# A change to a kernel

A Trainium2 kernel in Tile. Each change is traced through the code before it is run; then its result is given, and at the end why.

## The inputs

From the reference program:

~~~python
D_MODEL = 1024
BATCH = 1
SEQ = 1024
DEPTH = 1
HEAD_DIM = 64
NSA_HEADS = 8
NSA_KV = 2
NSA_REP = NSA_HEADS // NSA_KV
RWKV_HEADS = 8
NSA_WIDTH = NSA_HEADS * HEAD_DIM
RWKV_WIDTH = RWKV_HEADS * HEAD_DIM
MIX_WIDTH = NSA_WIDTH + RWKV_WIDTH
KV_WIDTH = NSA_KV * HEAD_DIM
ROPE_DIM = HEAD_DIM // 4
ROPE_THETA = 500000.0
CMP_BLOCK = 32
CMP_STRIDE = 16
CMP_HIDDEN = 256
SEL_BLOCK = 64
SEL_TOPK = 8
WINDOW = 512
Q_BLOCK = 128
DECAY_RANK = 64
ICLR_RANK = 64
RWKV_SHIFT_WIDTH = 3 * RWKV_WIDTH + DECAY_RANK + ICLR_RANK
IN_SIZES = (NSA_WIDTH, KV_WIDTH, KV_WIDTH, KV_WIDTH, KV_WIDTH, KV_WIDTH, KV_WIDTH,
            3 * NSA_HEADS, NSA_WIDTH, RWKV_SHIFT_WIDTH, RWKV_WIDTH)
IN_WIDTH = sum(IN_SIZES)
SCALE = HEAD_DIM ** -0.5
RMS_EPS = 1e-6
GN_EPS = 64e-5
NEG_INF = -1e30
FORCE_BONUS = 1e3
kernel_name = "hymba_nsa_rwkv7_hybrid"
_drawn_inputs = setup_inputs
def setup_inputs(seed: int = 0) -> dict:
    key = jax.random.key(seed)
    ks = jax.random.split(key, 24)
    f32 = jnp.float32
    def nrm(k, shape, scale):
        return jax.random.normal(k, shape, f32) * scale
    L = DEPTH
    return {
        "x": nrm(ks[0], (BATCH, SEQ, D_MODEL), 1.0),
        "norm_g": 1.0 + nrm(ks[1], (L, D_MODEL), 0.05),
        "w_in": nrm(ks[2], (L, D_MODEL, IN_WIDTH), D_MODEL ** -0.5),
        "cmp_pos_k": nrm(ks[3], (L, CMP_BLOCK, HEAD_DIM), 0.1),
        "cmp_w1_k": nrm(ks[4], (L, CMP_BLOCK * HEAD_DIM, CMP_HIDDEN), (CMP_BLOCK * HEAD_DIM) ** -0.5),
        "cmp_w2_k": nrm(ks[5], (L, CMP_HIDDEN, HEAD_DIM), CMP_HIDDEN ** -0.5),
        "cmp_pos_v": nrm(ks[6], (L, CMP_BLOCK, HEAD_DIM), 0.1),
        "cmp_w1_v": nrm(ks[7], (L, CMP_BLOCK * HEAD_DIM, CMP_HIDDEN), (CMP_BLOCK * HEAD_DIM) ** -0.5),
        "cmp_w2_v": nrm(ks[8], (L, CMP_HIDDEN, HEAD_DIM), CMP_HIDDEN ** -0.5),
        "shift_mu": jax.random.uniform(ks[9], (L, RWKV_SHIFT_WIDTH), f32),
        "decay_w0": jax.random.uniform(ks[10], (L, RWKV_WIDTH), f32, -4.0, 1.0),
        "decay_up": nrm(ks[11], (L, DECAY_RANK, RWKV_WIDTH), 0.1 * DECAY_RANK ** -0.5),
        "iclr_a0": nrm(ks[12], (L, RWKV_WIDTH), 0.5),
        "iclr_up": nrm(ks[13], (L, ICLR_RANK, RWKV_WIDTH), 0.5 * ICLR_RANK ** -0.5),
        "k_k": 0.85 + nrm(ks[14], (L, RWKV_WIDTH), 0.05),
        "k_a": 1.0 + nrm(ks[15], (L, RWKV_WIDTH), 0.05),
        "r_k": nrm(ks[16], (L, RWKV_WIDTH), 0.1),
        "gn_w": 1.0 + nrm(ks[17], (L, RWKV_WIDTH), 0.05),
        "gn_b": nrm(ks[18], (L, RWKV_WIDTH), 0.02),
        "w_out": nrm(ks[19], (L, MIX_WIDTH, D_MODEL), MIX_WIDTH ** -0.5),
        "final_g": 1.0 + nrm(ks[20], (D_MODEL,), 0.05),
    }
def setup_inputs(seed=0):
    import zlib
    import numpy as np
    out = dict(_drawn_inputs(seed))
    spreads = {}
    factors = {'cmp_pos_k': 8.0,
     'cmp_w1_k': 3.713,
     'cmp_w2_k': 3.753,
     'cmp_pos_v': 6.011,
     'decay_up': 8.0,
     'k_k': 6.378,
     'k_a': 2.952,
     'gn_w': 3.099,
     'gn_b': 7.681}
    for name, (base, spread) in spreads.items():
        noise = np.random.default_rng([zlib.crc32(name.encode()), seed]).standard_normal(out[name].shape)
        drawn = base * np.exp(spread * noise) if base else spread * noise
        out[name] = __import__('jax').numpy.asarray(drawn.astype(out[name].dtype))
    for name, factor in factors.items():
        out[name] = (out[name] * factor).astype(out[name].dtype)
    return out
~~~

## The kernel

This version passes the check below. Parts that the changes do not touch are left out, as marked.

~~~python
import math
from contextlib import ExitStack
import numpy as np
import concourse.bass as bass
import concourse.tile as tile
from concourse import mybir
from concourse.masks import make_identity
FT = mybir.dt.float32
FR = mybir.dt.float32r
BF = mybir.dt.bfloat16
I32 = mybir.dt.int32
AF = mybir.ActivationFunctionType
OP = mybir.AluOpType
AX = mybir.AxisListType
PSUM = bass.MemoryType.PSUM
DRAM = bass.MemoryType.DRAM
S = 1024
D = 1024
NEG = -1e30
C_Q, C_KC, C_VC, C_KS, C_VS, C_KW, C_VW, C_GL, C_GN, C_R = (
    0, 512, 640, 768, 896, 1024, 1152, 1280, 1304, 1816)
C_K, C_V, C_WD, C_GR = 2328, 2840, 3352, 3480
DECAY = math.exp(-0.5)
def shape_constants():
# ... lines 25 to 27 left out
    half = 8
# ... lines 29 to 57 left out
    aug = np.zeros((2, 40, S), f32)
# ... lines 59 to 63 left out
def trunk_kernel(ctx, tc, x, norm_g, w_in, cmp_pos_k, cmp_w1_k, cmp_w2_k, cmp_pos_v, cmp_w1_v,
                 cmp_w2_v, shift_mu, decay_w0, decay_up, iclr_a0, iclr_up, k_k, k_a, r_k, gn_w,
                 gn_b, w_out, final_g, rope, misc, late, aug, out, dbg=None):
    nc = tc.nc
    V, A, G, T = nc.vector, nc.scalar, nc.gpsimd, nc.tensor
    def plain(a):
        return a.bitcast(FT) if a.dtype == FR else a
    def dma(o, i):
        return nc.sync.dma_start(plain(o), plain(i))
# ... lines 73 to 75 left out
    def pool(stack, name, side=None, space=None, bufs=1):
        kw = dict(name=name, bufs=bufs, reuse_waits="tile")
        if side:
            kw["side"] = side
        if space:
            kw["space"] = space
        return stack.enter_context(tc.tile_pool(**kw))
    const = ctx.enter_context(tc.tile_pool(name="const", bufs=1, side="left"))
    small = ctx.enter_context(tc.tile_pool(name="small", bufs=2, side="left"))
    dram = ctx.enter_context(tc.tile_pool(name="dram", bufs=1, space=DRAM))
# ... lines 86 to 88 left out
    def psJ(name="pj"):
        return jps.tile([128, 512], FT, tag="J", name=name, bufs=2)
    def st(dt=FT, name="st"):
        return pj.tile([128, 512], dt, tag="st", name=name, bufs=3)
    def mm(o, l, r, start=True, stop=True):
# ... lines 94 to 99 stand in the diff
    pair01 = pj.tile([128, 128], BF, name="pair01")
    rst = pj.tile([128, 512], BF, name="rst")
    G.memset(rst, 1.0)
    G.memset(rst.rearrange("p (c t) -> p c t", t=64)[:, :, 0:1], 0.0)
    cols = const.tile([128, 80], FT, name="cols")
# ... lines 105 to 132 left out
    def hw0(f):
        return dv[:, 13 + f:14 + f]
    def ha0(f):
        return dv[:, 17 + f:18 + f]
    def kkc(f):
        return cols[:, 21 + f:22 + f]
    def ka1(f):
        return dv[:, 21 + f:22 + f]
    def ka2(f):
        return dv[:, 25 + f:26 + f]
    def rkc(f):
        return cols[:, 29 + f:30 + f]
    def gnw(f):
        return cols[:, 33 + f:34 + f]
    def gnb(f):
        return cols[:, 37 + f:38 + f]
    def rsqrt(pool, v, n, tag, wide=None):
# ... lines 150 to 152 left out
        V.tensor_scalar(ii, v.bitcast(I32), 1, None, op0=OP.arith_shift_right)
# ... lines 154 to 157 left out
        for i in range(3):
# ... lines 159 to 164 left out
                V.scalar_tensor_tensor(y, a, 1.5, y, op0=OP.add, op1=OP.mult)
            else:
                V.scalar_tensor_tensor(wide, a.unsqueeze(2).to_broadcast([128, n, 64]), 1.5,
                                       y.unsqueeze(2).to_broadcast([128, n, 64]),
                                       op0=OP.add, op1=OP.mult)
# ... lines 170 to 175 stand in the diff
    dKL = [dram.tile([128, S], FR, name=f"dKL{b}") for b in range(2)]
    dKC = [dram.tile([128, S], FT, name=f"dKC{b}") for b in range(2)]
    dKF = [dram.tile([128, S], FT, name=f"dKF{b}") for b in range(2)]
    dV = dram.tile([2, S, 128], FT, name="dV")
# ... lines 180 to 185 stand in the diff
    wv = w_in.rearrange("l (k p) c -> p (l k) c", p=128)
    gt = const.tile([128, 8, 24], FT, name="gt")
    def start_stage():
        sp = pool(start_stack, "start", "right")
        sps = pool(start_stack, "startps", "right", PSUM)
        gb = sp.tile([128, D], FT, name="gb")
        xr = x.rearrange("b (n p) d -> (b n) p d", p=128)
        xts = [sp.tile([128, D], FT, name=f"x{t}") for t in range(8)]
        for c in (slice(0, 512), slice(512, D)):
            dma(xts[0][:, c], xr[0][:, c])
        dma(gb, norm_g.to_broadcast([128, D]))
# ... lines 197 to 218 left out
        for t in range(8):
            xt = xts[t]
# ... lines 221 to 232 left out
            half, o = t // 4, slice((t % 4) * 128, (t % 4) * 128 + 128)
# ... lines 234 to 236 left out
            pv = p.rearrange("p (k t) -> p k t", t=128)
            A.activation(hh[half][:, :, o], pv, AF.Copy)
            V.tensor_tensor(hl[half][:, :, o], pv, hh[half][:, :, o].bitcast(FT), op=OP.subtract)
        for t in range(8):
            half, o = t // 4, slice((t % 4) * 128, (t % 4) * 128 + 128)
# ... lines 242 to 244 left out
            p = psJ("pv")
            for k in range(8):
                a, b = hh[half][:, k, o], hl[half][:, k, o]
                mm(p[:, :280], a, wh[k], start=(k == 0), stop=False)
                mm(p[:, :280], b, wh[k], start=False, stop=False)
                mm(p[:, :280], a, wl[k], start=False, stop=(k == 7))
            vs_ = st()
            A.activation(vs_[:, 0:256], p[:, 0:256], AF.Copy)
            dma(dV[:, t * 128:t * 128 + 128, :].rearrange("b t c -> t b c"),
                vs_[:, 0:256].rearrange("p (b c) -> p b c", b=2))
            A.activation(gt[:, t, :], p[:, 256:280], AF.Tanh, scale=0.5)
        V.tensor_scalar(gt, gt, 0.5, 0.5, op0=OP.mult, op1=OP.add)
        up = sp.tile([128, 3, 512], FR, name="up")
        for i in range(2):
            A.activation(up[:, i, :], ups[i], AF.Copy)
# ... lines 260 to 265 stand in the diff
        for src, n, dst in pieces:
            dma(raw[:, :, dst:dst + n], wv[:, ks, src:src + n])
        wh = pj.tile([128, 4, 128], FR, tag="wh", name=name + "h", bufs=3)
        wl = pj.tile([128, 4, 128], FR, tag="wl", name=name + "l", bufs=3)
        A.activation(wh, raw, AF.Copy)
        V.tensor_tensor(wl, raw, wh.bitcast(FT), op=OP.subtract)
        return wh, wl
    class Group:
        def __init__(self, name, pieces, use):
            self.name, self.pieces, self.use, self.w = name, pieces, use, []
        def load(self, n):
            while len(self.w) < n:
                self.w.append(load_w(self.pieces, self.name, len(self.w)))
        def run(self):
            for half in range(2):
                p = psJ("p_" + self.name)
                for k in range(8):
                    wh, wl = (t[:, k % 4, :] for t in self.w[k // 4])
                    a, b = hh[half][:, k, :], hl[half][:, k, :]
                    mm(p, wh, a, start=(k == 0), stop=False)
                    yield
                    mm(p, wl, a, start=False, stop=False)
                    yield
                    mm(p, wh, b, start=False, stop=(k == 7))
                    if k == 7:
                        self.use(p, half)
                    yield
    class Filler:
        def __init__(self, groups):
            self.groups, self.at, self.gen = groups, -1, None
        def step(self, n):
            while n and self.at < len(self.groups):
                if self.gen is None:
                    self.at += 1
                    if self.at == len(self.groups):
                        return
                    self.groups[self.at].load(2)
                    for g in self.groups[self.at + 1:self.at + 2]:
                        g.load(1)
                    self.gen = self.groups[self.at].run()
                try:
                    next(self.gen)
                    n -= 1
                except StopIteration:
                    self.gen = None
        def through(self, name):
            last = [g.name for g in self.groups].index(name)
            while self.at < last or (self.at == last and self.gen is not None):
                self.step(1)
    def shifted(i, outs):
        last = []
        def use(p, half):
            mt = pj.tile([128, 513], FT, tag="mt", name="mt", bufs=1)
            if half == 0:
                G.memset(mt[:, 0:1], 0.0)
            else:
                G.tensor_copy(mt[:, 0:1], last[0])
            A.activation(mt[:, 1:513], p, AF.Copy, scale=mu(i))
            if half == 0:
                last.append(small.tile([128, 1], FT, tag="last", name="last"))
                G.tensor_copy(last[0], mt[:, 512:513])
            V.scalar_tensor_tensor(outs[half], p, omm(i), mt[:, 0:512], op0=OP.mult, op1=OP.add)
        return use
    wS = pj.tile([128, S], FR, name="wS")
    aS = pj.tile([128, S], FR, name="aS")
    up_f = {}
    state = [None]
    HP = [slice(0, 64), slice(64, 128)]
    OP_ = [slice(64, 128), slice(0, 64)]
    def r2(name, bufs, shape=(128, 512), dt=FT):
        return rw.tile(list(shape), dt, tag=name, name=name, bufs=bufs)
    def e2(name, bufs, shape=(128, 512)):
        return re.tile(list(shape), FT, tag=name, name=name, bufs=bufs)
    def s2t():
        return e2("s2", 5)
    def psb1(tag, bufs=1):
        return lambda name: rps.tile([128, 512], FT, tag=tag, name=name, bufs=bufs)
# ... lines 343 to 362 stand in the diff
        A.activation(P, cum, AF.Exp)
        iP = s2t()
# ... lines 365 to 376 stand in the diff
            mm(p[:, 2 * c:2 * c + 2], sq[:, c * 128:(c + 1) * 128], mi[:, 0:128:64])
        ss = small.tile([128, 8], FT, tag="kss", name="kss")
        V.tensor_scalar(ss, p[:, :8], 1e-24, None, op0=OP.max)
        rn = s2t()
        rsqrt(small, ss, 8, "krs", v3(rn))
        yield
        pn = psE("pn")
# ... lines 384 to 390 stand in the diff
        V.scalar_tensor_tensor(ar[:, :, 0, 1:], kk3[:, :, 1:], -1.0, P3[:, :, :63],
                               op0=OP.mult, op1=OP.mult)
# ... lines 393 to 405 stand in the diff
        sv = s2t()
        V.tensor_tensor(sv, p, v, op=OP.mult)
# ... lines 408 to 414 stand in the diff
        ar, bk, v = u["ar"], u["bk"], u["v"]
        g = [r2(f"g{e}", 3, (128, 8, 2, 64)) for e in range(2)]
        cr = r2("cr", 1, (128, 8, 32))
        dA = dram.tile([2, 2, 8, 32, 32], FT, tag="dA", name="dA", bufs=2)
        dT = dram.tile([2, 2, 8, 32, 32], FT, tag="dT", name="dT", bufs=2)
        for q in range(2):
            p = [psB("pp"), psB("pp")]
            for c in range(4):
                for e in range(2):
                    l = bk[HP[e], q * 4 + c, e:e + 2, :].rearrange("p a t -> p (a t)")
                    mm(p[e][:, c * 128:(c + 1) * 128], l, ar[HP[e], q * 4 + c, :, :])
            for e in range(2):
                V.tensor_tensor(g[e][:, q * 4:q * 4 + 4].rearrange("p c a t -> p c (a t)"),
# ... lines 428 to 433 stand in the diff
                dma(dA[e, b].rearrange("c s t -> s c t"), g[e][rows, :, 0, b * 32:b * 32 + 32])
            dma(cr[e * 64:e * 64 + 32], g[e][e * 64:e * 64 + 32, :, 0, 32:64])
            dma(g[e][HP[e], :, 0, :], ar[HP[e], :, 0, :])
        la = r2("la", 1, (128, 32, 32))
        for q in range(4):
            dma(la[q * 32:(q + 1) * 32], dA.rearrange("e b c s t -> (e b c) s t"))
        lt = r2("lt", 1, (128, 8, 32))
        dma(lt.rearrange("p a b -> p (a b)"), misc[:, M_LANE:M_END])
        tmp = r2("ltmp", 1, (128, 80))
        for j in range(31):
            m, n = j // 4 + 1, 31 - j
            tv = tmp[:, :m * n].rearrange("p (m n) -> p m n", n=n)
            G.tensor_tensor(tv, la[:, j:j + 1, j + 1:].to_broadcast([128, m, n]),
                            lt[:, :m, j:j + 1].to_broadcast([128, m, n]), op=OP.mult)
            G.tensor_tensor(lt[:, :m, j + 1:], lt[:, :m, j + 1:], tv, op=OP.add)
        tt = r2("tt", 2, (128, 8, 64))
# ... lines 450 to 456 left out
        u.update(g=g, tt=tt, cr=cr)
        yield
    def wkv_values(n):
        u = U[n]
        bk, v = u["bk"], u["v"]
        x1 = [r2(f"x1{e}", 2, (128, 8, 64)) for e in range(2)]
        bt = [r2(f"bt{e}", 2, (128, 8, 64)) for e in range(2)]
        p = [psB("pbt"), psB("pbt")]
        for c in range(8):
            for e in range(2):
                T.transpose(p[e][:, c * 64:(c + 1) * 64],
                            bk[HP[e], c, e:e + 2, :].rearrange("p a t -> p (a t)"), ident[HP[e], HP[e]])
        for e in range(2):
            A.activation(bt[e].rearrange("p a b -> p (a b)"), p[e], AF.Copy)
        yield
        p = psB("pvt")
        for c in range(8):
            for e in range(2):
                mm(p[OP_[e], c * 64:(c + 1) * 64], v[HP[e], c * 64:(c + 1) * 64], center[HP[e], HP[e]])
        for e in range(2):
            A.activation(x1[e][OP_[e]].rearrange("p a b -> p (a b)"), p[OP_[e]], AF.Copy)
        u.update(x1=x1, bt=bt)
        yield
    def wkv_inverse(n):
        u = U[n]
        tt, cr = u["tt"], u["cr"]
        t11 = r2("t11", 1, (128, 8, 32))
        for e in range(2):
            rows = slice(e * 64, e * 64 + 32)
            V.transpose(t11[rows], tt[rows, :, 0:32])
        yield
        p = psN("px")
        for c in range(8):
            for e in range(2):
                rows, orow = slice(e * 64, e * 64 + 32), slice(e * 64 + 32, e * 64 + 64)
                mm(p[orow, c * 32:(c + 1) * 32], cr[rows, c, :], t11[rows, c, :])
        xs = t11
        for e in range(2):
            orow = slice(e * 64 + 32, e * 64 + 64)
            A.activation(xs[orow].rearrange("p a b -> p (a b)"), p[orow, :256], AF.Copy)
        yield
        p = psN("pt12")
        for c in range(8):
            for e in range(2):
                rows, orow = slice(e * 64, e * 64 + 32), slice(e * 64 + 32, e * 64 + 64)
                mm(p[rows, c * 32:(c + 1) * 32], xs[orow, c, :], tt[orow, c, 32:64])
        for e in range(2):
            rows = slice(e * 64, e * 64 + 32)
            V.tensor_copy(tt[rows, :, 32:64], p[rows, :256].rearrange("p (c t) -> p c t", t=32))
# ... lines 506 to 558 stand in the diff
        vv = small.tile([128, 8], FT, tag="yss", name="yss")
        V.tensor_scalar(vv, p[:, :8], 1.0 / 64, 64e-5, op0=OP.mult, op1=OP.add)
        rs = r2("nq", 1)
        rsqrt(small, vv, 8, "yrs", v3(rs))
        yield
        pn = psN("pyn")
        for c in range(4):
            T.transpose(pn[:, c * 128:(c + 1) * 128], rs[:, c * 128:(c + 1) * 128], ident)
# ... lines 567 to 574 stand in the diff
            o = st(name="silu")
            A.activation(o, p, AF.Tanh, scale=0.5)
            V.scalar_tensor_tensor(o, o, 1.0, p, op0=OP.add, op1=OP.mult)
            dma(dst[:, half * 512:half * 512 + 512], o)
        return use
    def split_out(scale, dfull, dh, dl, rows0):
        def use(p, half):
            hs = slice(half * 512, half * 512 + 512)
            a, ah, al = st(FT, "spa"), st(FR, "sph"), st(FR, "spl")
            A.activation(a, p, AF.Copy, scale=scale)
            A.activation(ah, a, AF.Copy)
            V.tensor_tensor(al, a, ah.bitcast(FT), op=OP.subtract)
            dma(dfull[rows0:rows0 + 128, hs], a)
            for e in range(2):
                r = slice(e * 64 + 16, e * 64 + 64)
                o = slice(rows0 + e * 64 + 16, rows0 + e * 64 + 64)
                dma(dh[o, hs], ah[r, :])
                dma(dl[o, hs], al[r, :])
        return use
    def rotate(n, srcs, dhs, dls):
# ... lines 595 to 611 left out
        A.activation(h_[:rows], a[:rows], AF.Copy)
# ... lines 613 to 617 left out
    def compress(b, w1, w2):
        kc = []
        for g in range(2):
            k2 = c4([128, S], FT, "kc2")
            dma(k2[0:64, :], dKC[b][g * 64:g * 64 + 64, :])
            dma(k2[64:128, 0:1023], dKC[b][g * 64:g * 64 + 64, 1:1024])
            kc.append(k2.rearrange("p (b s) -> p s b", s=16))
        w1v = w1.rearrange("l (u p) c -> p (l u) c", p=128)
# ... lines 626 to 633 stand in the diff
            uh, o = q // 2, (q % 2) * 8
            pos = cols[:, 41 + 16 * b + 4 * q:45 + 16 * b + 4 * q]
# ... lines 636 to 649 stand in the diff
            for n in range(2):
                for e in range(2):
                    mm(p[e * 64:e * 64 + 64, :126], w2t[:, n, :], s2[:, n, :], start=(n == 0),
                       stop=(n == 1))
            for e in range(2):
                es = slice(e * 64, e * 64 + 64)
                A.activation(kcD[es, :, e, 0:63], p[es, :126].rearrange("p (g b) -> p g b", g=2),
                             AF.Copy, scale=0.5)
        else:
            V.memset(vc, 0.0)
            for n in range(2):
                for g in range(2):
                    mm(p[g * 64:g * 64 + 63, :64], s2[:, n, g * 63:g * 63 + 63], w2t[:, n, :],
# ... lines 663 to 684 stand in the diff
        vt.append(t)
    def load_queries(i, n):
        L = {"n": n}
        qs = slice(i * 128, i * 128 + 128)
        hv = dQH.rearrange("(h d) t -> d h t", d=64)[:, :, qs]
# ... lines 690 to 692 left out
        L["q1"] = aq.tile([128, 8, 128], FR, tag="q1", name="q1", bufs=2)
        dma(L["q1"][0:64], hv)
        dma(L["q1"][64:128], lv)
        for b in range(2):
            L["q2", b] = aq.tile([104, 8, 128], FR, tag="q2", name="q2", bufs=3)
            dma(L["q2", b][0:64], hv)
        return L
    def compressed(i, L):
# ... lines 701 to 708 left out
        V.tensor_reduce(m8, s8, axis=AX.X, op=OP.max)
        pe = h2("pc", 2, (128, 8, 64))
        V.tensor_tensor(pe, s8, m8.unsqueeze(2).to_broadcast([128, 8, 64]), op=OP.subtract)
        A.activation(pe, pe, AF.Exp)
        z8 = sm.tile([128, 8], FT, tag="z8", name="z8")
        V.tensor_reduce(z8, pe, axis=AX.X, op=OP.add)
# ... lines 715 to 719 left out
        if i >= 4:
            V.tensor_tensor(pe, pe, z8.unsqueeze(2).to_broadcast([128, 8, 64]), op=OP.mult)
            sp = sm.tile([128, 2, 68], FT, tag="sp", name="sp")
# ... lines 723 to 735 left out
            for g in range(2):
                t8 = sm.tile([128, 8], FT, tag="t8", name="t8")
                V.max(t8, im[:, g, :])
                sl = sm.tile([128, 16], FT, tag="sl", name="sl")
# ... lines 740 to 765 left out
    def row_max(i, b, L):
        k0 = span(i, b)
# ... lines 768 to 770 left out
        q1 = L["q1"]
# ... lines 772 to 807 left out
        V.tensor_tensor(L["q2", b][64:104], p[64:104, None, :128].to_broadcast([40, 8, 128]),
                        rowsel[64:104, :].unsqueeze(2).to_broadcast([40, 8, 128]), op=OP.mult)
        yield
    def row_max_pieces(i, b):
        k0 = span(i, b)
# ... lines 813 to 890 left out
    def load_w_out():
        wn = w_out.rearrange("l (n x) c -> (l n) x c", x=512)
        for k in range(8):
            raw = f4([128, D], FT, "wor")
            if k < 4:
                for g in range(2):
                    r0 = g * 256 + k * 64
# ... lines 898 to 907 left out
    mix = {}
# ... lines 909 to 912 left out
    def mix_rwkv(i):
        qs = slice(i * 128, i * 128 + 128)
        mix[i] = [at.tile([128, 8, 128], FR, tag=n, name=n, bufs=2) for n in ("mh", "ml")]
# ... lines 916 to 918 left out
        G.tensor_tensor(yr, yr, sr, op=OP.mult)
        A.activation(yr, yr, AF.Copy, scale=0.5)
        split_mix(i, 4, yr)
    def output(i, tags=(0, 0)):
        mh, ml = mix[i]
        xt = f4([128, D], FT, "xt")
        dma(xt, xr[i])
        ss = sm.tile([128, 2], FT, tag="oss", name="oss")
        for half in range(2):
            hs = slice(half * 512, half * 512 + 512)
# ... lines 929 to 939 left out
        G.tensor_tensor(xt[:, hs], xt[:, hs], fg[:, hs], op=OP.mult)
# ... lines 941 to 944 left out
        V.scalar_tensor_tensor(xt[:, 0:512], xt[:, 0:512], rs, fg[:, 0:512], op0=OP.mult,
                               op1=OP.mult)
        A.activation(xt[:, hs], xt[:, hs], AF.Copy, scale=rs)
        for half in range(2):
            hs = slice(half * 512, half * 512 + 512)
            dma(orr[i][:, hs], xt[:, hs])
        yield
    start_stage()
    start_stack.close()
# ... lines 954 to 971 stand in the diff
        def use(p, half):
            t = ts[half] = st()
            sh(p, half)
            hs = slice(half * 512, half * 512 + 512)
            lo = st(FR)
            A.activation(t[0:64], t[0:64], AF.Tanh)
            for r, o, d in ((HP[0], HP[1], wS), (HP[1], HP[0], aS)):
                A.activation(d[r, hs], t[r], AF.Copy)
                V.tensor_tensor(lo[r], t[r], d[r, hs].bitcast(FT), op=OP.subtract)
                dma(d[o, hs], lo[r])
        return Group("wda", [(C_WD, 128, 0)], use)
    def g_gr(f):
        return Group(f"gr{f}", [(C_GR + f * 128, 128, 0)], silu2(dSR[f]))
    def g_kc(b):
        def use(p, half):
            a = st(name="kca")
            A.activation(a, p, AF.Copy)
            dma(dKC[b][:, half * 512:half * 512 + 512], a)
        return Group(f"kc{b}", [((C_KC, C_VC)[b], 128, 0)], use)
    def g_k(b):
        return Group(("ks", "kw")[b], [((C_KS, C_KW)[b], 128, 0)], split_out(1.0, dKF[b], dKH[b], dKL[b], 0))
    def g_q(r):
        return Group(f"q{r}", [(C_Q + r * 128, 128, 0)], split_out(0.125, dQ, dQH, dQL, r * 128))
    def g_gn(r):
        return Group(f"gn{r}", [(C_GN + r * 64, 64, 0), (C_GN + 256 + r * 64, 64, 64)], silu2(dSG[r]))
    groups = ([g_wda()] + [g_rkv(f, i) for f in range(4) for i in range(3)] + [g_kc(0), g_kc(1)]
              + [g_k(0), g_k(1)] + [g_q(r) for r in range(4)] + [g_gn(r) for r in range(4)]
# ... lines 999 to 1006 stand in the diff
            return next(gen, None)
    def whole(gen):
        with tc.high_priority(offset=100000):
            for _ in gen:
# ... lines 1011 to 1028 stand in the diff
    kcD = const.tile([128, 2, 2, 64], FT, name="kcD")
# ... lines 1030 to 1036 stand in the diff
        cp = pool(cmp_stack, "cp", "right")
        lc = c4([128, L_IMP], FT, "lc")
# ... lines 1039 to 1079 stand in the diff
    ka = pool(ctx, "ka", "right")
    sm = pool(ctx, "sm", "right", bufs=2)
    ps = pool(ctx, "ps2", "right", PSUM)
    def psb(tag, bufs):
        return lambda name: ps.tile([128, 512], FT, tag=tag, name=name, bufs=bufs)
    psT, psS, psM = psb("T", 2), psb("S", 2), psb("M", 2)
    PEQ = {mybir.EngineType.PE}
    nmt = [[ka.tile([128, 104], FT, name=f"nm{b}{j}") for j in range(2)] for b in range(2)]
    for b in range(2):
        for j in range(2):
            G.memset(nmt[b][j][:, 0:96], 0.0)
    identb = ka.tile([128, 128], BF, name="identb")
    V.tensor_copy(identb, ident)
# ... lines 1093 to 1097 left out
    aq = pool(aq_stack, "aq", "right")
    def h2(name, bufs, shape=(128, 512)):
        return aq.tile(list(shape), FT, tag=name, name=name, bufs=bufs)
    TILES = (1, 5, 4, 3, 6, 2, 7, 0)
    L = load_queries(TILES[0], 0)
# ... lines 1103 to 1112 left out
    at = pool(ctx, "at", "left")
# ... lines 1114 to 1118 left out
    def a2(name, bufs, shape=(128, 512)):
        return at.tile(list(shape), FT, tag=name, name=name, bufs=bufs)
    def f4(shape, dt, name):
        return at.tile(shape, dt, tag="f4", name=name, bufs=2)
    def w4(shape, dt, name):
        return at.tile(shape, dt, tag="w4", name=name, bufs=16)
    fg = a2("fg", 1, (128, D))
    dma(fg, final_g.unsqueeze(0).to_broadcast([128, D]))
    outs = [output(i, (0, n > 5)) for n, i in enumerate(TILES)]
    class Side:
        def __init__(self):
            self.pieces = []
        def add(self, gen, n, start=0.0, stop=1.0):
            for k in range(n):
                self.pieces.append((start + (stop - start) * (k + 0.5) / n, len(self.pieces), gen))
        def at(self, gen, steps, nk):
# ... lines 1135 to 1150 left out
    before = None
    with tc.manual_schedule(engines=PEQ):
        for n, i in enumerate(TILES):
# ... lines 1154 to 1157 left out
            for b in range(2):
                side = Side()
# ... lines 1160 to 1177 left out
            L = L1
# ... lines 1179 to 1191 left out
def kernel(**inputs):
# ... lines 1193 to 1197 left out
    for name in _INS + _CONST:
        a = np.ascontiguousarray(given[name])
        arrays[f"in_{name}_dram"] = a
        args.append(nc.dram_tensor(f"in_{name}_dram", a.shape, mybir.dt.from_np(a.dtype),
                                   kind="ExternalInput").ap())
    for i, (shape, dtype) in enumerate(_OUTS):
        dt = mybir.dt.from_np(np.dtype(dtype))
        args.append(nc.dram_tensor(f"out_{i}_dram", shape, dt, kind="ExternalOutput").ap())
# ... lines 1206 to 1210 left out
~~~

## The check

Each version is built for the chip and then run in the instruction-level simulator with its race detector on. The run must end, and the outputs must be finite and agree with the reference within bounds. A version can fail by a data race, a semaphore race, a deadlock, NaN or inf, wrong values, a read of memory that it has not written, or a refusal by the build. The simulator fills memory that was never written with NaN and refuses most reads of bytes that still belong to an earlier tile. Tile gives a tile its slot at its first write; tiles of one tag take their slots in the order in which the code first writes them, while other ready work may be reordered; a deadlock over slots is found when the kernel is built. The race detector takes semaphore waits and drains, with what follows from them, as order. Queue order serves between TensorE's matmuls and transposes, except in the row-tile case below; on another engine it does not order a compute instruction's write after an earlier compute instruction's read, whatever the distance. It also counts as data races, when nothing orders them, two engines on one PSUM bank and 32-partition quadrant, reads included; two matmuls from different row tiles of one tiling mode into one bank and quadrant; and two Pool instructions in which different Q7 cores both read or both write the same 16 partitions, the cores being counted from each operand's start partition. A wait on an engine's compute instruction covers its earlier compute instructions. Most reads of SBUF or PSUM bytes last written under another tensor's name are refused, padding included.

## Change 1, to the kernel above

~~~diff
--- before.py
+++ after.py
@@ -94,6 +94,9 @@
         return T.matmul(o, l, r, start=start, stop=stop)
     ident = const.tile([128, 128], FT, name="ident")
     make_identity(nc, ident)
+    id2 = const.tile([128, 64], FT, name="id2")
+    for e in range(2):
+        G.tensor_copy(id2[e * 64:e * 64 + 64, :], ident[e * 64:e * 64 + 64, e * 64:e * 64 + 64])
     mi = pj.tile([128, M_LANE - M_ONES], FT, name="mi")
     ones2 = mi[:, 0:128]
     center = mi[:, 128:256]
@@ -170,6 +173,7 @@
         return y
     dQ = dram.tile([512, S], FT, name="dQ")
     dU = dram.tile([128, 3, 512], FR, name="dU")
+    dG = dram.tile([2, 40, S], FR, name="dG")
     dQH = dram.tile([512, S], FR, name="dQH")
     dQL = dram.tile([512, S], FR, name="dQL")
     dKH = [dram.tile([128, S], FR, name=f"dKH{b}") for b in range(2)]
@@ -180,6 +184,7 @@
     dSG = dram.tile([4, 128, S], FT, name="dSG")
     dS = [dram.tile([128, 512], FT, name=f"dS{n}") for n in range(8)]
     dY = dram.tile([4, 128, S], FT, name="dY")
+    dM = [dram.tile([4, 128, S], FT, name=f"dM{i}") for i in range(3)]
     dSR = dram.tile([4, 128, S], FT, name="dSR")
     hh = [pj.tile([128, 8, 512], FR, name=f"hh{i}") for i in range(2)]
     hl = [pj.tile([128, 8, 512], FR, name=f"hl{i}") for i in range(2)]
@@ -260,6 +265,11 @@
             r = slice(i * 64, i * 64 + 64)
             G.tensor_tensor(up[r, 2, :], ups[i][r], up[r, i, :].bitcast(FT), op=OP.subtract)
         dma(dU, up)
+        ar_ = sp.tile([40, 2, S], FT, name="augr")
+        dma(ar_, aug.rearrange("b p t -> p b t"))
+        ag = sp.tile([40, 2, S], FR, name="aug")
+        A.activation(ag, ar_, AF.Copy)
+        dma(dG.rearrange("b p t -> p b t"), ag)
     def load_w(pieces, name, q):
         ks = slice(4 * q, 4 * q + 4)
         raw = pj.tile([128, 4, 128], FT, tag="wr", name=name + "r", bufs=1)
@@ -343,20 +353,31 @@
     psE, psB, psN, psC, psY = psb1("E"), psb1("B", 2), psb1("N"), psb1("C"), psb1("Y")
     def v3(t, n=64):
         return t.rearrange("p (c t) -> p c t", t=n)
+    FI = (slice(0, 256), slice(256, 512))
+    def wkv_load(n):
+        fp, qd = n // 4, n % 4
+        ts_ = slice(qd * 256, qd * 256 + 256)
+        rkv = [e2("mix" + "rkv"[i], 2) for i in range(3)]
+        for i in range(3):
+            dma(rkv[i].rearrange("p (f t) -> p f t", f=2),
+                dM[i].rearrange("f p t -> p f t")[:, 2 * fp:2 * fp + 2, ts_])
+        if qd == 0:
+            up_f[fp] = rw.tile([128, 3, 256], FR, tag="up", name="up", bufs=1)
+            dma(up_f[fp], dU[:, :, fp * 256:fp * 256 + 256])
+        U[n] = dict(rkv=rkv)
     def wkv_elementwise(n):
-        f, hf = n // 2, n % 2
-        r, k, v = (mixed[f, i][hf] for i in range(3))
-        hs = slice(hf * 512, hf * 512 + 512)
-        fs = slice(f * 128, f * 128 + 128)
-        if hf == 0:
-            up_f[f] = rw.tile([128, 3, 128], FR, tag="up", name="up", bufs=2)
-            dma(up_f[f], dU[:, :, fs])
-        up = up_f[f]
+        fp, qd = n // 4, n % 4
+        r, k, v = U[n]["rkv"]
+        hs = slice(qd * 256, qd * 256 + 256)
+        up = up_f[fp]
         p = psE("pw")
-        mm(p, up[:, 0, :], wS[:, hs], stop=False)
-        mm(p, up[0:64, 2, :], wS[0:64, hs], start=False)
+        for fi in range(2):
+            fs = slice(fi * 128, fi * 128 + 128)
+            mm(p[:, FI[fi]], up[:, 0, fs], wS[:, hs], stop=False)
+            mm(p[:, FI[fi]], up[0:64, 2, fs], wS[0:64, hs], start=False)
         cum = s2t()
-        A.activation(cum, p, AF.Tanh, bias=hw0(f), scale=0.5)
+        for fi in range(2):
+            A.activation(cum[:, FI[fi]], p[:, FI[fi]], AF.Tanh, bias=hw0(2 * fp + fi), scale=0.5)
         G.tensor_scalar(cum, cum, -0.5 * DECAY, -0.5 * DECAY, op0=OP.mult, op1=OP.add)
         V.tensor_tensor_scan(cum, rst, cum, 0.0, op0=OP.mult, op1=OP.add)
         P = s2t()
@@ -365,12 +386,16 @@
         A.activation(iP, cum, AF.Exp, scale=-1.0)
         yield
         p = psE("pa_")
-        mm(p, up[:, 1, :], aS[:, hs], stop=False)
-        mm(p, up[64:128, 2, :], aS[64:128, hs], start=False)
+        for fi in range(2):
+            fs = slice(fi * 128, fi * 128 + 128)
+            mm(p[:, FI[fi]], up[:, 1, fs], aS[:, hs], stop=False)
+            mm(p[:, FI[fi]], up[64:128, 2, fs], aS[64:128, hs], start=False)
         th = s2t()
-        A.activation(th, p, AF.Tanh, bias=ha0(f), scale=0.5)
+        for fi in range(2):
+            A.activation(th[:, FI[fi]], p[:, FI[fi]], AF.Tanh, bias=ha0(2 * fp + fi), scale=0.5)
         sq = s2t()
-        A.activation(sq, k, AF.Square, scale=kkc(f))
+        for fi in range(2):
+            A.activation(sq[:, FI[fi]], k[:, FI[fi]], AF.Square, scale=kkc(2 * fp + fi))
         yield
         p = psE("pss")
         for c in range(4):
@@ -384,7 +409,9 @@
         for c in range(4):
             T.transpose(pn[:, c * 128:(c + 1) * 128], rn[:, c * 128:(c + 1) * 128], ident)
         kkn = s2t()
-        V.scalar_tensor_tensor(kkn, k, kkc(f), pn, op0=OP.mult, op1=OP.mult)
+        for fi in range(2):
+            V.scalar_tensor_tensor(kkn[:, FI[fi]], k[:, FI[fi]], kkc(2 * fp + fi), pn[:, FI[fi]],
+                                   op0=OP.mult, op1=OP.mult)
         ar = r2("ar", 3, (128, 8, 2, 64))
         bk = e2("bk", 1, (128, 8, 3, 64))
         kk3, P3, iP3, th3 = v3(kkn), v3(P), v3(iP), v3(th)
@@ -393,13 +420,17 @@
         A.activation(ar[:, :, 0, 0:1], kk3[:, :, 0:1], AF.Copy, scale=-1.0)
         V.scalar_tensor_tensor(kkn, th, 1.0, kkn, op0=OP.add, op1=OP.mult)
         V.scalar_tensor_tensor(bk[:, :, 0, :], kk3, 0.5, iP3, op0=OP.mult, op1=OP.mult)
-        V.tensor_scalar(th, th, ka2(f), ka1(f), op0=OP.mult, op1=OP.add)
+        for fi in range(2):
+            V.tensor_scalar(th[:, FI[fi]], th[:, FI[fi]], ka2(2 * fp + fi), ka1(2 * fp + fi),
+                            op0=OP.mult, op1=OP.add)
         G.tensor_tensor(th, th, k, op=OP.mult)
         V.tensor_tensor(bk[:, :, 1, :], th3, iP3, op=OP.mult)
         dma(bk[64:128, :, 2, :], bk[64:128, :, 0, :])
         G.tensor_tensor(ar[:, :, 1, :], v3(r), P3, op=OP.mult)
         rk = s2t()
-        V.scalar_tensor_tensor(rk, r, rkc(f), th, op0=OP.mult, op1=OP.mult)
+        for fi in range(2):
+            V.scalar_tensor_tensor(rk[:, FI[fi]], r[:, FI[fi]], rkc(2 * fp + fi), th[:, FI[fi]],
+                                   op0=OP.mult, op1=OP.mult)
         yield
         p = psE("pbon")
         mm(p, ones2, rk)
@@ -408,7 +439,10 @@
         dma(dS[n], sv)
         PC = small.tile([128, 8], FT, tag="PC", name="PC", bufs=4)
         V.tensor_copy(PC, P3[:, :, 63])
-        U[n] = dict(ar=ar, bk=bk, PC=PC, v=v, f=f, hf=hf)
+        dg = r2("dg", 3, (128, 8, 64))
+        G.tensor_tensor(dg, id2.unsqueeze(1).to_broadcast([128, 8, 64]),
+                        PC.unsqueeze(2).to_broadcast([128, 8, 64]), op=OP.mult)
+        U[n].update(ar=ar, bk=bk, PC=PC, v=v, dg=dg)
         yield
     def wkv_products(n):
         u = U[n]
@@ -428,6 +462,10 @@
                                 p[e].rearrange("p (c t) -> p c t", t=128),
                                 pair01.unsqueeze(1).to_broadcast([128, 4, 128]), op=OP.mult)
             yield
+        b2 = bk[:, :, 0:2, :].rearrange("p c a t -> p c (a t)")
+        V.tensor_tensor(b2, b2, u["PC"].unsqueeze(2).to_broadcast([128, 8, 128]), op=OP.mult)
+        b3 = bk[64:128, :, 2, :]
+        G.tensor_tensor(b3, b3, u["PC"][64:128].unsqueeze(2).to_broadcast([64, 8, 64]), op=OP.mult)
         for e in range(2):
             for b in range(2):
                 rows = slice(e * 64 + b * 32, e * 64 + b * 32 + 32)
@@ -506,53 +544,56 @@
         yield
     def wkv_chain(n):
         u = U[n]
-        g, x1, bt, tt, ar, PC = (u[n] for n in ("g", "x1", "bt", "tt", "ar", "PC"))
-        for e in range(2):
-            if u["hf"] == 0:
-                G.memset(x1[e][HP[e], 0, :], 0.0)
-            else:
-                V.tensor_copy(x1[e][HP[e], 0, :], state[0][HP[e], :])
+        fp, qd = n // 4, n % 4
+        g, x1, bt, tt, ar, dg = (u[k] for k in ("g", "x1", "bt", "tt", "ar", "dg"))
+        if qd == 0:
+            for e in range(2):
+                G.memset(x1[e][HP[e], 0:8:4, :], 0.0)
         py = psY("py")
-        for c in range(8):
+        pairs = [(fi, e) for fi in range(2) for e in range(2)]
+        for c in range(4):
             pc = psC("pc")
-            o = slice(c * 64, c * 64 + 64)
-            z = small.tile([128, 64], FT, tag="z", name="z", bufs=1)
-            s0 = small.tile([128, 64], FT, tag="s0", name="s0")
-            for e in range(2):
-                mm(pc[HP[e], 0:64], g[e][:, c, 0, :], x1[e][:, c, :])
-            V.tensor_copy(z, pc[:, 0:64])
-            for e in range(2):
-                A.activation(s0[HP[e]], x1[e][HP[e], c, :], AF.Copy, scale=PC[HP[e], c:c + 1])
-            for e in range(2):
-                ins = mm(py[HP[e], o], x1[e][HP[e], c, :], ar[HP[e], c, 1, :], stop=False)
-            yield ins
-            for e in range(2):
-                ins = mm(pc[HP[e], 64:128], tt[HP[e], c, :], z[HP[e], :])
-            V.tensor_copy(x1[0][HP[0], c, :], pc[HP[0], 64:128])
-            A.activation(x1[1][HP[1], c, :], pc[HP[1], 64:128], AF.Copy)
-            yield ins
-            for e in range(2):
-                ins = mm(pc[HP[e], 128:192], bt[e][:, c, :], x1[e][:, c, :])
-            if c < 7:
-                for e in range(2):
-                    V.scalar_tensor_tensor(x1[e][HP[e], c + 1, :], pc[HP[e], 128:192],
-                                           PC[HP[e], c:c + 1], s0[HP[e], :], op0=OP.mult, op1=OP.add)
-            elif u["hf"] == 0:
-                st_ = small.tile([128, 64], FT, tag="st", name="st", bufs=1)
-                V.scalar_tensor_tensor(st_, pc[:, 128:192], PC[:, c:c + 1], s0, op0=OP.mult,
-                                       op1=OP.add)
-                state[0] = st_
-            for e in range(2):
-                ins = mm(py[HP[e], o], x1[e][:, c, :], g[e][:, c, 1, :], start=False)
-            if c == 7:
+            pv = pc[:, 0:384].rearrange("p (f w) -> p f w", w=192)
+            z = small.tile([128, 2, 64], FT, tag="z", name="z", bufs=1)
+            sl = (c, 4 + c)
+            for fi, e in pairs:
+                mm(pv[HP[e], fi, 0:64], g[e][:, sl[fi], 0, :], x1[e][:, sl[fi], :])
+            V.tensor_copy(z, pv[:, :, 0:64])
+            for fi, e in pairs:
+                o = slice(sl[fi] * 64, sl[fi] * 64 + 64)
+                mm(py[HP[e], o], x1[e][HP[e], sl[fi], :], ar[HP[e], sl[fi], 1, :], start=(fi == 0),
+                   stop=False)
+            yield
+            for fi, e in pairs:
+                mm(pv[HP[e], fi, 64:128], tt[HP[e], sl[fi], :], z[HP[e], fi, :])
+            to, at_ = (x1, c + 1) if c < 3 else (U[n + 1]["x1"], 0) if qd < 3 else (None, 0)
+            if to:
+                for fi, e in pairs:
+                    mm(pv[HP[e], fi, 128:192], dg[HP[e], sl[fi], :], x1[e][HP[e], sl[fi], :],
+                       start=(fi == 0), stop=False)
+            V.tensor_copy(x1[0][HP[0], c:8:4, :], pv[HP[0], :, 64:128])
+            A.activation(x1[1][HP[1], c:8:4, :], pv[HP[1], :, 64:128], AF.Copy)
+            yield
+            if to:
+                for fi, e in pairs:
+                    mm(pv[HP[e], fi, 128:192], bt[e][:, sl[fi], :], x1[e][:, sl[fi], :],
+                       start=False, stop=(fi == 1))
+                V.tensor_copy(to[0][HP[0], at_:8:4, :], pv[HP[0], :, 128:192])
+                A.activation(to[1][HP[1], at_:8:4, :], pv[HP[1], :, 128:192], AF.Copy)
+            for fi, e in pairs:
+                o = slice(sl[fi] * 64, sl[fi] * 64 + 64)
+                mm(py[HP[e], o], x1[e][:, sl[fi], :], g[e][:, sl[fi], 1, :], start=False,
+                   stop=(fi == 1))
+            if c == 3:
                 sq, y = r2("nq", 1), r2("ny", 1)
                 A.activation(sq, py, AF.Square)
-                A.activation(y, py, AF.Copy, scale=gnw(u["f"]))
+                for fi in range(2):
+                    A.activation(y[:, FI[fi]], py[:, FI[fi]], AF.Copy, scale=gnw(2 * fp + fi))
                 u.update(sq=sq, y=y)
-            yield ins
+            yield
     def wkv_norm(n):
         u = U[n]
-        f, hf, sq, y = (u[k] for k in ("f", "hf", "sq", "y"))
+        fp, qd, sq, y = n // 4, n % 4, u["sq"], u["y"]
         p = psN("pvar")
         for c in range(4):
             mm(p[:, 2 * c:2 * c + 2], sq[:, c * 128:(c + 1) * 128], mi[:, 0:128:64])
@@ -567,8 +608,11 @@
         sv = r2("nq", 1)
         dma(sv, dS[n])
         V.tensor_tensor(y, y, pn, op=OP.mult)
-        V.scalar_tensor_tensor(y, y, gnb(f), sv, op0=OP.add, op1=OP.add)
-        dma(dY[f, :, hf * 512:hf * 512 + 512], y)
+        for fi in range(2):
+            V.scalar_tensor_tensor(y[:, FI[fi]], y[:, FI[fi]], gnb(2 * fp + fi), sv[:, FI[fi]],
+                                   op0=OP.add, op1=OP.add)
+        dma(dY.rearrange("f p t -> p f t")[:, 2 * fp:2 * fp + 2, qd * 256:qd * 256 + 256],
+            y.rearrange("p (f t) -> p f t", f=2))
         yield
     def silu2(dst):
         def use(p, half):
@@ -626,8 +670,7 @@
         w2t = cp.tile([128, 2, 64], FT, tag="w2", name="w2", bufs=1)
         dma(w2t, w2.rearrange("l (n p) d -> p (l n) d", p=128))
         s2 = cp.tile([128, 2, 126], FT, tag="cs2", name="cs2", bufs=1)
-        p = psE("pcm")
-        for q in range(4):
+        def load(q):
             wt = c4([128, 4, 256], FT, "w1")
             dma(wt, w1v[:, q * 4:q * 4 + 4, :])
             xt = c4([128, 4, 2, 63], FT, "xc")
@@ -636,14 +679,24 @@
             for g in range(2):
                 V.tensor_tensor(xt[:, :, g, :], kc[g][:, o:o + 8:2, uh:uh + 63],
                                 pos.unsqueeze(2).to_broadcast([128, 4, 63]), op=OP.add)
+            return wt, xt
+        ready = [load(0), load(1)]
+        yield
+        p = psE("pcm")
+        for q in range(4):
+            wt, xt = ready.pop(0)
             for u in range(4):
                 for n in range(2):
                     mm(p[:, n * 126:n * 126 + 126], wt[:, u, n * 128:(n + 1) * 128],
                        xt[:, u].rearrange("p g b -> p (g b)"), start=(q == 0 and u == 0 and n == 0),
                        stop=(q == 3 and u == 3 and n == 1))
+            if q < 2:
+                ready.append(load(q + 2))
+            yield
         p2 = p[:, 0:252].rearrange("p (n c) -> p n c", n=2)
         A.activation(s2, p2, AF.Tanh, scale=0.5)
         V.scalar_tensor_tensor(s2, s2, 1.0, p2, op0=OP.add, op1=OP.mult)
+        yield
         p = psE("pcm2")
         if b == 0:
             G.memset(kcD, 0.0)
@@ -663,22 +716,20 @@
                        start=(n == 0), stop=(n == 1))
             for g in range(2):
                 A.activation(vc[g * 64:g * 64 + 63, :], p[g * 64:g * 64 + 63, :64], AF.Copy, scale=0.5)
+        yield
     K1, K2, vt = {}, {}, []
     def load_keys(b):
-        ag = aq.tile([104, 8, 128], FR, tag="q2", name="ag", bufs=3).bitcast(FT).rearrange(
-            "p h t -> p (h t)")
         for g in range(2):
             gs = slice(g * 64, g * 64 + 64)
             k1 = ka.tile([128, S], FR, name=f"k1{b}{g}")
             for e in range(2):
                 dma(k1[e * 64:e * 64 + 64, :], dKH[b][gs, :])
             K1[b, g] = k1
-        dma(ag[64:104, :], aug[b])
         for g in range(2):
             gs = slice(g * 64, g * 64 + 64)
             k2 = ka.tile([104, S], FR, name=f"k2{b}{g}")
             dma(k2[0:64, :], dKL[b][gs, :])
-            A.activation(k2[64:104, :], ag[64:104, :], AF.Copy)
+            dma(k2[64:104, :], dG[b])
             K2[b, g] = k2
         t = ka.tile([128, 8, 128], FT, name=f"vt{b}")
         dma(t, dV[b].rearrange("(n p) c -> p n c", p=128))
@@ -954,18 +1005,14 @@
     rw = pool(rwkv_stack, "rw", "right")
     rps = pool(rwkv_stack, "rps", "right", PSUM)
     re = pool(elem_stack, "re", "right")
-    mixed = {}
     def g_rkv(f, i):
-        outs = []
+        ts = [None, None]
+        sh = shifted(i * 4 + f, ts)
         def use(p, half):
-            if not outs:
-                outs.append(shifted(i * 4 + f, mixed[f, i]))
-            outs[0](p, half)
-        mixed[f, i] = [None, None]
-        def start(p, half):
-            mixed[f, i][half] = e2("mix" + "rkv"[i], 3)
-            use(p, half)
-        return Group("rkv"[i] + str(f), [((C_R, C_K, C_V)[i] + f * 128, 128, 0)], start)
+            t = ts[half] = st(name="mix")
+            sh(p, half)
+            dma(dM[i][f, :, half * 512:half * 512 + 512], t)
+        return Group("rkv"[i] + str(f), [((C_R, C_K, C_V)[i] + f * 128, 128, 0)], use)
     def g_wda():
         ts = [None, None]
         sh = shifted(12, ts)
@@ -999,8 +1046,8 @@
               + [g_gr(r) for r in range(4)])
     groups = {g.name: g for g in groups}
     filler = Filler([groups[n] for n in
-                     ("wda r0 k0 v0 kc0 kc1 k1 ks kw r1 v1 r2 v2 k2 r3 k3 v3 q0 gn2 q2 q3 q1 gn3 gr1 "
-                      "gn1 gn0 gr0 gr2 gr3").split()])
+                     ("wda r0 r1 k0 k1 v0 v1 kc0 kc1 ks kw q0 r2 r3 k2 k3 v2 v3 q1 q2 q3 "
+                      "gn1 gn0 gn2 gn3 gr0 gr1 gr2 gr3").split()])
     U = {}
     def piece(gen):
         with tc.high_priority(offset=100000):
@@ -1011,18 +1058,14 @@
                 pass
     def weave(n, sides, quota):
         chain = wkv_chain(n)
-        for j in range(24):
+        for j in range(12):
             with tc.high_priority(offset=200000):
-                ins = next(chain)
-            for at, every, gen, *need in sides:
-                if need and j == at:
-                    filler.through(need[0])
-                if j >= at and (j - at) % every == 0:
-                    piece(gen)
-            with tc.issue_after(ins.ins):
-                filler.step(quota)
-        for gen in (chain,) + tuple(s[2] for s in sides):
-            whole(gen)
+                next(chain)
+            filler.step(quota // 2)
+            for gen in sides.get(j, ()):
+                piece(gen)
+            filler.step(quota - quota // 2)
+        whole(chain)
     TRI, EDGE, TRI_T, EDGE_T = range(4)
     maskb = const.tile([128, 4, 128], BF, name="maskb")
     cmb = const.tile([128, 8, 64], BF, name="cmb")
@@ -1030,7 +1073,7 @@
     vc = const.tile([128, 64], FT, name="vc")
     cmp_stack = ExitStack()
     def c4(shape, dt, name):
-        return cp.tile(shape, dt, tag="c4", name=name, bufs=7)
+        return cp.tile(shape, dt, tag="c4", name=name, bufs=6)
     def keys_stage():
         elem_stack.close()
         nonlocal cp
@@ -1039,41 +1082,52 @@
         dma(lc, late[:, 0:L_IMP])
         G.tensor_copy(maskb.rearrange("p a b -> p (a b)"), lc[:, 0:512])
         G.tensor_copy(cmb.rearrange("p a b -> p (a b)"), lc[:, L_CM:L_CM + 512])
+        yield
+        yield from compress(0, cmp_w1_k, cmp_w2_k)
         rotate(4, dKF, dKH, dKL)
         yield
-        compress(0, cmp_w1_k, cmp_w2_k)
-        yield
-        compress(1, cmp_w1_v, cmp_w2_v)
-        yield
-    def queries_stage():
-        filler.through("q3")
+        yield from compress(1, cmp_w1_v, cmp_w2_v)
         rotate(8, [dQ], [dQH], [dQL])
         yield
     cp = None
-    filler.through("v0")
+    filler.through("v1")
+    wkv_load(0)
+    wkv_load(1)
     whole(wkv_elementwise(0))
     whole(wkv_products(0))
     whole(wkv_values(0))
-    filler.through("kw")
+    filler.through("kc1")
     whole(wkv_elementwise(1))
-    filler.through("k1")
+    filler.through("ks")
     whole(wkv_inverse(0))
     whole(wkv_products(1))
-    for n in range(8):
-        sides = []
-        if n < 7:
-            sides.append((2, 1, wkv_values(n + 1)))
-        if n > 0:
-            sides.append((0, 4, wkv_norm(n - 1)))
-        if n < 7:
-            sides.append((8, 1, wkv_inverse(n + 1)))
-        if n < 6:
-            sides.append((8, 3, wkv_elementwise(n + 2), f"v{(n + 2) // 2}"))
-            sides.append((22, 1, wkv_products(n + 2)))
-        if n == 7:
-            sides.append((0, 2, keys_stage()))
-            sides.append((14, 6, queries_stage()))
-        weave(n, sides, (4, 4, 4, 3, 3, 5, 4, 4)[n])
+    filler.through("kw")
+    keys = keys_stage()
+    QUOTA = (9, 9, 9, 9, 9, 8, 8, 8)
+    with tc.manual_schedule(engines={mybir.EngineType.PE}):
+        for n in range(8):
+            sides = {}
+            def side(gen, *steps):
+                for j in steps:
+                    sides.setdefault(j, []).append(gen)
+            if n > 0:
+                side(wkv_norm(n - 1), 0, 3)
+            if n < 7:
+                side(wkv_values(n + 1), 1, 2, 2)
+                side(wkv_inverse(n + 1), 5, 6, 8)
+            if n < 6:
+                if n == 2:
+                    filler.through("v3")
+                wkv_load(n + 2)
+                side(wkv_elementwise(n + 2), 2, 3, 4, 7, 9)
+                side(wkv_products(n + 2), 10, 11, 11)
+            if n == 6:
+                filler.through("q3")
+                side(keys, 3, 6, 7, 8, 9, 10, 11)
+            if n == 7:
+                side(keys, 0, 1, 2, 3, 4, 5, 6, 7, 8, 9, 10)
+            weave(n, sides, QUOTA[n])
+    whole(keys)
     whole(wkv_norm(7))
     cmp_stack.close()
     rwkv_stack.close()
~~~

### Trace

1. Hunks in order.
- `id2` [128,64] const tile, two Pool copies from `ident`.
- New DRAM tiles `dG`, `dM[0..2]`; `aug` goes through `augr`, `aug` (FR) to `dG`.
- `wkv_load`: tags `mixr/k/v` with 2 bufs, read from `dM`; `up` becomes [128,3,256], 1 buf.
- `wkv_elementwise`: unit n is a feature pair `fp` and a quarter `qd`; bank E is written per half `FI`; new `dg`, 3 bufs.
- `wkv_products`: `bk` scaled in place by `PC`.
- `wkv_chain`: rewritten, 4 trips; bank C (`pc`) holds two 192-column areas, bank Y (`py`) two interleaved groups.
- `wkv_norm`: new `dY` indices.
- `compress` becomes a generator with prefetch; `c4` 7 to 6 bufs.
- `load_keys` fills `k2[64:104]` from `dG`.
- `g_rkv` stores to `dM`; new filler order, `weave`, manual PE order.

2. `id2`. Copy e=0 reads `ident[0:64, 0:64]`, copy e=1 reads `ident[64:128, 64:128]`; partition sets are disjoint. Counting cores from each operand's start, the e=1 copy has core 0 on partitions 64-79. The `dg` instruction reads `id2` from partition 0, a read after a write that Tile waits on. `make_identity` wrote or read `ident` earlier; its lines are left out. `b3` on Pool reads `PC[64:128]` from start 64 (core 0 on 64-79), while the `dg` instruction reads `PC` from start 0 (core 4 on 64-79): two Pool reads of the same 16 partitions by different cores. Are they ordered? `b3` writes `bk[64:128,:,2,:]`, which the e=1 matmuls (`e:e + 2`) read, so it waits on TensorE. Those matmuls read `ar`, whose Pool write is traced before `dg`; no printed line makes them wait on `dg`. The pair is possibly unordered.

3. `dM` readers. `wkv_load(0)`, `(1)` follow `filler.through("v1")`, which covers r0, r1, k0, k1, v0, v1 in both halves: f=0,1 complete. `wkv_load(4)` at n=2 follows `through("v3")`. `wkv_load(2)` reuses the slots of unit 0, whose `v` was last read in `wkv_values(0)`, traced earlier. At n=1, `wkv_load(3)` needs unit 1's `v` slot, read by `wkv_values(1)` in weave 0. Slots are free in time. `up` with one slot: reloaded at n=2, last reader is elementwise(3) in weave 1.

4. Bank E in elementwise. fi=0 group: start, then accumulate, columns 0:256; fi=1 starts afterwards and clears bits only, data in 0:256 stays. The accumulating matmul uses `up[0:64,2,fs]` (K=64, row tile 0) or `up[64:128,...]` (row tile 64) beside K=128 matmuls, a different tiling mode. Within `pw` both K=64 matmuls are row tile 0; within `pa_` both are row tile 64. No two row tiles of one mode meet in one tile.

5. Bank C values, trip c=0. `pv` area fi covers columns fi·192 to fi·192+192. First four matmuls write 0:64 and 192:256, each with start, none accumulating. `tt` matmuls write 64:128 and 256:320 with start. Then `dg` matmuls in `pairs` order (0,0),(0,1),(1,0),(1,1): fi=0 starts and clears the bank on quadrants 0-1 (e=0) or 2-3 (e=1), writing 128:192; fi=1 finds 320:384 clear and overwrites. The `bt` matmuls add onto both. No start comes between. The skill page "PSUM — Partial Sum Buffer" gives this idiom as sound for disjoint columns.

6. Row tiles in banks C and Y. `tt[HP[e]]` and `dg[HP[e]]` have K=64 at row 0 into partitions 0-63 for e=0 and row 64 into 64-127 for e=1: different quadrants. Among the K=64 matmuls, one row tile per quadrant holds in `py` too.

7. Bank Y, all trips. `py` is one tile. c=0: (fi=0) starts, columns 0:64, clearing all bits; fi=1 overwrites 256:320; the closing matmuls add to both in the same trip. c=1: start clears bits, writes 64:128; 320:384 is clear and overwritten. c=3 ends with 192:256 and 448:512. All 512 columns are written before `A.activation(sq, py, ...)`.

8. Order of `dg` matmuls against the `x1` overwrite. The `dg` matmuls read state S in `x1[e][HP[e], sl]` and are traced before `V.tensor_copy(x1[0][HP[0], c:8:4, :], ...)`, so the copy waits on them and U replaces S afterwards. VectorE reads `pv[HP[0]]`, ScalarE `pv[HP[1]]`: different quadrants, and Tile serializes same-bank pairs of engines. The arithmetic: old S' = PC·(btᵀx1) + PC·S. New: `dg` is diagonal in PC, giving PC·S; `bt` is built from `bk` scaled along its partition (channel) axis, which becomes the output partition of btᵀx1. The scaling is traced after the product matmuls and before `wkv_values`: products(n+2) finishes at j=11 of weave n, values(n+2) runs in weave n+1. `bk` has one slot: elementwise(n+2) writes it in its fourth piece, j=7, after values(n+1) read it at j=1. For e=1, `bk` index 2 is scaled by `b3`, index 1 by `b2`. Equal in value.

9. State handoff. At c=3, qd<3: writes `U[n+1]["x1"][e][HP[e], 0:8:4]`; values(n+1) set `x1` in its second piece at j=2 of weave n. Two slots, units n and n+1. At qd=0 the memset, traced after values, writes `HP[e]`, and values write `OP_[e]`: disjoint partitions. `rst` resets every 64 columns, fitting 4 chunks per half. `dg` with 3 slots: units n, n+1, n+2 live in weave n, written at j=9.

10. Generator counts. Chain: 3 yields × 4 = 12. Elementwise 5 yields, 5 steps. Products 3 yields, values 2, inverse 3, norm 2: all covered. Keys: 1 + 7 + 1 + 7 + 1 = 17 pieces, 18 steps. `keys_stage` starts at n=6, j=3 with `elem_stack.close()`; values(7) finished tracing at j=2.

11. `c4` with 6 slots. Piece 1: `lc` (read by two Pool copies, then free). Compress: `k2`×2, load(0) and load(1) 4 tiles: 6 after `lc` is released. load(2) is traced after the q=0 matmuls and takes their two slots; `kc` stays until load(3). Each slot waits on earlier-traced work, so no cycle shows. `rotate` is left out, its tag use unseen. Bank E is free from elementwise after weave 5; `pcm` has one group spanning yields, other tags in other banks.

12. Space. `re` drops three 2 KiB slots; `rw` gains `dg` 3×2 KiB, `up` stays 3 KiB in total; `id2` 256 B; `start` gains 2×8 KiB. The totals cannot be formed. `dG` is FR written by plain DMA from rounded `ag`, read into FR `k2` as with `dKL`.

13. Weighing. Values, PSUM flags and slots close. Two risks remain: the 16 KiB growth of `start`, unsummed, and step 2. In step 2, the products matmuls do not depend on `dg`, but Tile adds waits from tile access history; whether it orders this read pair is not shown. `b3` overlaps no printed wait on a Pool instruction at or after `dg`; however, at unit 0 nothing else on Pool between them is printed, and `dg` depends on `PC` and `id2` only. In the weaves, TensorE waits on later Pool work from fillers and chain memsets may or may not cover it. The fault is possible, not certain. The riskiest certain-to-run access, the interleaved accumulation in `pc`, is closed by `start=(fi == 0)`. The forecast leans to a pass, with a data race on `PC` as the leading alternative.

Verdict before the run: it passes the check (chance of passing: 57 in 100).

### Result

The version passed the check. It also gave the right result on a Trainium2 chip.

## Why change 1 passed

A near version read memory that it had not written, or went out of bounds:

~~~text
RuntimeError: Attempt to read data for sbuf tensor bk_1338 (id: 223) accessed memory that's potentially conflicting with
  - x3_129 (line 198, 
~~~

From that version to this one (the hunks that bear on the fault; 2 others are left out):

~~~diff
--- before.py
+++ after.py
@@ -463,6 +463,8 @@
                                 pair01.unsqueeze(1).to_broadcast([128, 4, 128]), op=OP.mult)
             yield
-        bf_ = bk.rearrange("p c a t -> p c (a t)")
-        V.tensor_tensor(bf_, bf_, u["PC"].unsqueeze(2).to_broadcast([128, 8, 192]), op=OP.mult)
+        b2 = bk[:, :, 0:2, :].rearrange("p c a t -> p c (a t)")
+        V.tensor_tensor(b2, b2, u["PC"].unsqueeze(2).to_broadcast([128, 8, 128]), op=OP.mult)
+        b3 = bk[64:128, :, 2, :]
+        G.tensor_tensor(b3, b3, u["PC"][64:128].unsqueeze(2).to_broadcast([64, 8, 64]), op=OP.mult)
         for e in range(2):
             for b in range(2):
~~~

The in-place scaling of `bk` by `PC` was the most fragile place. `bk` has shape (128, 8, 3, 64). Indices 0 and 1 are written on all 128 partitions by the two VectorE instructions into `bk[:, :, 0, :]` and `bk[:, :, 1, :]`. Before the scaling, index 2 is written only by `dma(bk[64:128, :, 2, :], bk[64:128, :, 0, :])`, so `bk[0:64, :, 2, :]` has no printed writer.

The near version scaled `bf_`, all 192 columns per chunk on 128 partitions, and so read those 64 partitions × 8 × 64 unwritten elements. Its message names `bk_1338` as conflicting with `x3_129`, a tile of the closed `start` pool, likely the earlier owner of those bytes. The rule comes from the check and its message: most reads of bytes last written under another tensor's name are refused.

This version splits the scaling. `b2 = bk[:, :, 0:2, :]` covers 128 written columns on all partitions, and `b3 = bk[64:128, :, 2, :]` covers only the half that the DMA wrote. In the earlier kernel the readers were `bk[HP[e], ..., e:e + 2, :]`, which reach index 2 only for e=1, on partitions 64-127.

No printed line other than that scaling reads `bk[0:64, :, 2, :]`, so the near version's stray read would likely not have changed outputs on a chip (not run).

The trace in hindsight. Step 8 came nearest: "index 2 is scaled by `b3`, index 1 by `b2`". It checked values and never stated that `bk[0:64, :, 2, :]` is unwritten, the real risk; step 13 named `pc` as riskiest instead.

In step 12, "`up` stays 3 KiB in total" is true: it held 2 × 3 × 128 × 4 = 3072 bytes and holds 3 × 256 × 4 = 3072; "`re` drops three 2 KiB slots" also stands.

The result settles both open doubts for the check: the Pool read pair on `PC` raised no race, and `start` fitted. Steps 2, 11 and 12 rested on left-out lines (`make_identity`, `rotate`, pool totals).

To carry over. When a change adds an in-place operation over a tile whose slices are written on different partition ranges, list the writer of every slice and partition range that the new operand spans, since a flattened view also reads the parts that earlier readers skipped.
